# A change to a kernel

A Trainium2 kernel in raw Bass. Each change is traced through the code before it is run; then its result is given, and at the end why.

## The inputs

From the reference program:

~~~python
D_MODEL = 1024
BATCH = 1
SEQ = 512
DEPTH = 1
CHUNK = 64
QBLK = 128
N_HEADS_A = 4
HEAD_DIM_A = 64
V_DIM_A = 2 * HEAD_DIM_A
ATTN_WIDTH = N_HEADS_A * V_DIM_A
CONV_WIDTH = D_MODEL // 2
CONV_K = 31
N_REL_BUCKETS = 32
REL_MAX_DIST = 128
N_GROUPS = 8
EXPERTS_PER_GROUP = 8
N_EXPERTS = N_GROUPS * EXPERTS_PER_GROUP
TOP_K = 2
D_EXPERT = D_MODEL // 2
MOE_BLK = 128
EPS = 1e-6
Q_COLS = N_HEADS_A * 2 * HEAD_DIM_A
K_COLS = N_HEADS_A * 2 * HEAD_DIM_A
V_COLS = ATTN_WIDTH
GLU_COLS = 2 * CONV_WIDTH
GATE_COLS = 2 * D_MODEL
IN_COLS = Q_COLS + K_COLS + V_COLS + GLU_COLS + GATE_COLS
kernel_name = "hybrid_diffattn_conformer_hmoe_block"
_drawn_inputs = setup_inputs
def setup_inputs(seed: int = 0) -> dict:
    key = jax.random.key(seed)
    ks = jax.random.split(key, 26)
    def nrm(k, shape, scale):
        return jax.random.normal(k, shape, jnp.float32) * scale
    L, D = DEPTH, D_MODEL
    return {
        "x": nrm(ks[0], (BATCH, SEQ, D), 1.0),
        "w_in": nrm(ks[1], (L, D, IN_COLS), D ** -0.5),
        "lambda_q1": nrm(ks[2], (L, HEAD_DIM_A), 0.1),
        "lambda_k1": nrm(ks[3], (L, HEAD_DIM_A), 0.1),
        "lambda_q2": nrm(ks[4], (L, HEAD_DIM_A), 0.1),
        "lambda_k2": nrm(ks[5], (L, HEAD_DIM_A), 0.1),
        "g_subln": 1.0 + nrm(ks[6], (L, V_DIM_A), 0.02),
        "rel_bias": nrm(ks[7], (N_REL_BUCKETS, N_HEADS_A), 0.2),
        "w_attn_up": nrm(ks[8], (L, ATTN_WIDTH, D), ATTN_WIDTH ** -0.5),
        "w_dw": nrm(ks[9], (L, CONV_K, CONV_WIDTH), CONV_K ** -0.5),
        "b_dw": nrm(ks[10], (L, CONV_WIDTH), 0.02),
        "g_conv_ln": 1.0 + nrm(ks[11], (L, CONV_WIDTH), 0.02),
        "b_conv_ln": nrm(ks[12], (L, CONV_WIDTH), 0.02),
        "w_conv_pw2": nrm(ks[13], (L, CONV_WIDTH, D), CONV_WIDTH ** -0.5),
        "b_conv_pw2": nrm(ks[14], (L, D), 0.02),
        "w_out": nrm(ks[15], (L, D, D), D ** -0.5),
        "g_mix": 1.0 + nrm(ks[16], (L, D), 0.02),
        "g_ffn": 1.0 + nrm(ks[17], (L, D), 0.02),
        "w_router_group": nrm(ks[18], (L, D, N_GROUPS), D ** -0.5),
        "b_router_group": nrm(ks[19], (L, N_GROUPS), 0.01),
        "w_router_expert": nrm(ks[20], (L, D, N_EXPERTS), D ** -0.5),
        "b_router_expert": nrm(ks[21], (L, N_EXPERTS), 0.01),
        "w_exp_gate": nrm(ks[22], (L, N_EXPERTS, D, D_EXPERT), D ** -0.5),
        "w_exp_up": nrm(ks[23], (L, N_EXPERTS, D, D_EXPERT), D ** -0.5),
        "w_exp_down": nrm(ks[24], (L, N_EXPERTS, D_EXPERT, D), D_EXPERT ** -0.5),
        "g_final": 1.0 + nrm(ks[25], (D,), 0.02),
    }
def setup_inputs(seed=0):
    import zlib
    import numpy as np
    out = dict(_drawn_inputs(seed))
    spreads = {}
    factors = {'g_subln': 10.534,
     'g_conv_ln': 13.082,
     'b_conv_ln': 13.62,
     'b_conv_pw2': 10.194,
     'b_router_group': 25.118,
     'b_router_expert': 30.363,
     'g_final': 7.924,
     'lambda_k2': 2.728,
     'g_ffn': 5.582}
    for name, (base, spread) in spreads.items():
        noise = np.random.default_rng([zlib.crc32(name.encode()), seed]).standard_normal(out[name].shape)
        drawn = base * np.exp(spread * noise) if base else spread * noise
        out[name] = __import__('jax').numpy.asarray(drawn.astype(out[name].dtype))
    for name, factor in factors.items():
        out[name] = (out[name] * factor).astype(out[name].dtype)
    return out
~~~

## The kernel

This version passes the check below. Parts that the changes do not touch are left out, as marked.

~~~python
import math
from contextlib import ExitStack
import numpy as np
import concourse.bass as bass
from concourse import mybir
F32 = mybir.dt.float32
I32 = mybir.dt.int32
U32 = mybir.dt.uint32
F32R = mybir.dt.float32r
ALU = mybir.AluOpType
ACT = mybir.ActivationFunctionType
X = mybir.AxisListType.X
P = 128
SEQ, D = 512, 1024
T = SEQ // P
KD = D // P
CHUNK = 64
HEADS, HD, VD = 4, 64, 128
CW = 512
KC = CW // P
TAPS = 31
EARLY = (18, 10, 5)
BUCKETS, MAX_DIST = 32, 128
GROUPS, EPG = 8, 8
NE = GROUPS * EPG
DE = 512
BLK = 64
# ... lines 28 to 30 left out
NW = 512
# ... lines 32 to 37 left out
VEC, NVEC = {}, 0
for _n, _r in VEC_ROWS:
    VEC[_n] = NVEC
    NVEC += _r
CONST = {}
# ... lines 43 to 48 left out
def constants():
# ... lines 50 to 72 left out
    large = exact + (np.log(nf / np.float32(exact)) / np.float32(math.log(MAX_DIST / exact))
                     * np.float32(exact)).astype(np.int32)
    bucket = np.where(rel > 0, BUCKETS // 2, 0) + np.where(n < exact, n, np.minimum(large, 2 * exact - 1))
    put("bucket", np.arange(BUCKETS)[:, None] == bucket[None])
    return c
GLU = [("glu_b", 0), ("glu_a", 0), ("glu_b", 1), ("glu_b", 2), ("glu_a", 1), ("glu_b", 3), ("glu_a", 2), ("glu_a", 3)]
def plan():
    tiles = [("vec", 0)]
    tiles += [("xT", c) for c in range(KD)]
    tiles += GLU + [("strip", h) for h in range(HEADS)]
    tiles += [("q", m) for m in range(HEADS)] + [("k", m) for m in range(HEADS)]
    tiles += [("v", t) for t in range(T)]
    for m in range(2 * KD):
        tiles.append(("gate", m))
        if m == 5:
# ... lines 88 to 96 stand in the diff
            tiles += [("hT", 2 * t - 2), ("hT", 2 * t - 1)]
    tiles += [("hT", 2 * T - 2), ("hT", 2 * T - 1)]
# ... lines 99 to 101 left out
CHUNKS = ["glu_b", "glu_a", "q", "k", "v", "g0", "g1", "g2", "g3", "pw2", "up", "o0", "o1"]
LAST_TILE = {"glu_b": ("glu_b", 3), "glu_a": ("glu_a", 3), "q": ("q", 3), "k": ("k", 3), "v": ("v", 3),
             "g0": ("gate", 3), "g1": ("gate", 7), "g2": ("gate", 11), "g3": ("gate", 15),
             "pw2": ("yc", KD - 1), "up": ("ya", KD - 1), "o0": ("out", 6), "o1": ("out", 7)}
PLACE = {"glu_b": 0, "glu_a": 1, "q": 0, "k": 1, "v": 0, "g0": 1, "g1": 0, "g2": 1, "g3": 0,
         "pw2": 1, "up": 2, "o0": 0, "o1": 1}
NRING = 3
PIECES = GLU + [(name, j) for name in CHUNKS[2:9] for j in range(4)]
PIECE_TILE = [("v", T - 1) if name == "v" else
              ("gate", 4 * int(name[1]) + j) if name[0] == "g" and name[1:].isdigit() else (name, j)
              for name, j in PIECES]
BY_SCALAR = 24
def place_user(n):
# ... lines 115 to 117 left out
def conv_groups():
    done, groups = [0] * KC, []
    def take(n, upto):
        group = []
        for _ in range(n):
            c = min(range(upto), key=lambda i: done[i])
            group.append((done[c], c))
            done[c] += 1
        groups.append(group)
    for m in range(KC - 1):
        take(EARLY[m], m + 1)
    take(KC * TAPS - sum(EARLY), KC)
    return groups
CONV = conv_groups()
CONV_AT = {op: n for n, op in enumerate(op for group in CONV for op in group)}
def block_kernel(nc, a, out):
# ... lines 134 to 137 left out
    with ExitStack() as ctx:
        def sb(name, shape, dt=F32):
            return ctx.enter_context(nc.sbuf_tensor("sb_" + name, shape, dt))
# ... lines 141 to 146 left out
        def sem(name):
            return ctx.enter_context(nc.semaphore(name))
        consts = sb("consts", [P, NCONST])
        x, x_r = overlaid("x", [P, T, D])
        h2_sb, hT = overlaid("hT", [P, KD, SEQ])
# ... lines 152 to 154 left out
        pad = sb("pad", [P, KC, SEQ + TAPS - 1])
        conv = sb("conv", [P, KC, SEQ])
        strip = sb("strip", [P, HEADS, SEQ])
# ... lines 158 to 165 left out
        vec = sb("vec", [P, NVEC])
        taps = sb("taps", [P, KC, TAPS])
        def const(name, rows=P):
            at, w = CONST[name]
            return consts[0:rows, at:at + w]
        ident = const("ident")
# ... lines 172 to 174 left out
        dense_r = weights_r[:, 0:6, :, :].rearrange("p a b c -> p (a b c)")
        gates = dense[:, 0:16 * SEQ].rearrange("p (m s) -> p m s", s=SEQ)
        w_high = {name: ring_r[:, 2, :, :] for name in CHUNKS[:9]}
        w_high["v"] = dense_r[:, 8 * SEQ:16 * SEQ].rearrange("p (c n) -> p c n", n=NW)
        def high_of(n):
            at = (n % 4) * P
            return w_high[PIECES[n][0]][:, :, at:at + P]
        qT = dense[:, 16 * SEQ:20 * SEQ].rearrange("p (m s) -> p m s", s=SEQ)
        kT = dense[:, 20 * SEQ:24 * SEQ].rearrange("p (m s) -> p m s", s=SEQ)
        w_low = {name: ring_r[:, PLACE[name], :, :] for name in CHUNKS[:9]}
        hT_low = x_r[:, :, :].rearrange("p t d -> p (t d)").rearrange("p (c s) -> p c s", s=SEQ)
        xn = dense[:, 0:T * D].rearrange("p (t d) -> p t d", t=T)
        sig_b = scratch[:, 0:2048].rearrange("p (m s) -> p m s", s=SEQ)
# ... lines 188 to 194 stand in the diff
        rows_sb = scratch[:, 768:1280]
# ... lines 196 to 229 left out
        ps_s = ps("scores", [P, 2, 512])
        ps_t = ps("aT", [P, 512])
        ps_o = ps("o", [P, 512])
        ps_oT = ps("oT", [P, P])
        conv_sum = [ps_s[:, 0, :], ps_s[:, 1, :], ps_t[:, :], ps_o[:, :]]
        ps_gu, ps_rows, ps_hTb = bank
        ps_actT = ps_t
        ps_y, ps_slots = ps_s[:, 0, :], ps_s[:, 1, :]
        in_const, in_small, in_bcast = sem("in_const"), sem("in_small"), sem("in_bcast")
# ... lines 239 to 241 left out
        bias_out, in_strip = sem("bias_out"), sem("in_strip")
        tile_done = sem("tile_done")
# ... lines 244 to 248 left out
        eps_set, conv_step, var_step = sem("eps_set"), sem("conv_step"), sem("var_step")
        vec_ready, hT_high = sem("vec_ready"), sem("hT_high")
        high_s, high_g, w_split = sem("high_s"), sem("high_g"), sem("w_split")
        rb_done, rb_ready = sem("rb_done"), sem("rb_ready")
        lam_sum, lam_exp = sem("lam_sum"), sem("lam_exp")
        pad_zero = sem("pad_zero")
# ... lines 255 to 262 stand in the diff
        x2_sq, x2_rms = sem("x2_sq"), sem("x2_rms")
# ... lines 264 to 283 left out
        def cols(n):
            col[0] += n
            assert col[0] <= 512
# ... lines 287 to 294 stand in the diff
        dest = cols(2 * T)
        small_i = sb("small_i", [P, MAXB], I32)
        count_i = sb("count_i", [1, 1], I32)
# ... lines 298 to 304 stand in the diff
        w_in = ap("w_in")[0].rearrange("(c p) n -> p c n", p=P)
        OQ, OK, OV, OG = 0, 512, 1024, 1536
# ... lines 307 to 310 left out
        for j in range(4):
            at = OG + 2 * CW + j * NW
# ... lines 313 to 321 left out
        def chunk(name):
            i = PLACE[name]
            if name in ("up", "pw2"):
                return ring[:, i, :, :].rearrange("p (c h) n -> p c (h n)", c=KC)
            return ring[:, i, :, :]
        def chunk_ready(eng, name):
            before = [c for c in CHUNKS[:CHUNKS.index(name)] if PLACE[c] == PLACE[name]]
            eng.wait_ge(in_ring[PLACE[name]], 16 * (len(before) + 1))
        def tile_ready(eng, kind, m):
            eng.wait_ge(tile_done, AT[kind, m] + 1)
        def copied(kind, m):
            return bank_out[AT[kind, m] % NBANK]
        def tile_out(eng, kind, m):
            eng.wait_ge(copied(kind, m), AT[kind, m] // NBANK + 1)
        def bank_of(kind, m):
            return bank[AT[kind, m] % NBANK]
        STEPS = HEADS * T
        block = ctx.enter_context(nc.Block())
        @block.sync
        def _(sp):
# ... lines 342 to 411 left out
            for t in range(T):
                dst = dense[:, t * 2048:(t + 1) * 2048]
# ... lines 414 to 420 left out
        def _(pool):
            pool.memset(pad[:, :, 0:TAPS - 1], 0.0).then_inc(pad_zero, 1)
            pool.memset(tick[:, 0:2], 0.0).then_inc(tick_set, 1)
            pool.wait_ge(tick_set, 1)
            def split(n):
                name, j = PIECES[n]
                raw = chunk(name)[:, :, j * P:(j + 1) * P]
                high = high_of(n)
                if n < BY_SCALAR:
                    pool.wait_ge(high_s, n + 1)
                else:
                    chunk_ready(pool, name)
                    tile_ready(pool, *place_user(n))
                    pool.tensor_copy(high, raw).then_inc(high_g, 1)
                    pool.wait_ge(high_g, n + 1 - BY_SCALAR)
                pool.tensor_tensor(w_low[name][:, :, j * P:(j + 1) * P], raw, high.bitcast(F32), ALU.subtract).then_inc(w_split, 1)
            for n in range(len(PIECES)):
                split(n)
                if n == 2:
                    pool.wait_ge(rb_ready, 2)
                    pool.dma_start(bias_dram, scratch[0:HEADS, 0:5 * P]).then_inc(bias_out, 16)
# ... lines 442 to 474 left out
        def _(act_e):
            n_link = [0]
            def link(ins):
                n_link[0] += 1
                ins.then_inc(link_s, 1)
                act_e.wait_ge(link_s, n_link[0])
            act_e.dma_start(consts[:, :], ap("consts")).then_inc(in_const, 16)
            at = 0
# ... lines 483 to 492 left out
            for t in range(T):
                act_e.wait_ge(x_sq, t + 1)
                act_e.activation(rms[:, t:t + 1], ssq[:, t:t + 1], ACT.Sqrt, bias=eps_col).then_inc(x_rms, 1)
            act_e.wait_ge(rb_done, 1)
            act_e.activation(scratch[0:HEADS, 0:512], ps_s[0:HEADS, 0, :], ACT.Copy).then_inc(rb_ready, 1)
            act_e.activation(scratch[0:HEADS, 512:640], ps_s[0:HEADS, 1, 0:P], ACT.Copy).then_inc(rb_ready, 1)
            def high_part(n):
                name, j = PIECES[n]
                chunk_ready(act_e, name)
                if place_user(n):
                    tile_ready(act_e, *place_user(n))
                act_e.activation(high_of(n), chunk(name)[:, :, j * P:(j + 1) * P], ACT.Copy).then_inc(high_s, 1)
            act_e.wait_ge(vec_ready, 1)
            for c in range(KD):
                tile_ready(act_e, "xT", c)
                act_e.activation(hT[:, c, :], bank_of("xT", c)[:, :], ACT.Copy,
                                 scale=vec[:, VEC["g_mix"] + c:VEC["g_mix"] + c + 1]).then_inc(hT_high, 1)
                if c == 5:
                    high_part(0)
            for n in range(1, 4):
                high_part(n)
            act_e.wait_ge(bias_out, 16)
            for n, (name, m) in enumerate(GLU):
                if name == "glu_b":
                    tile_ready(act_e, "glu_b", m)
                    act_e.activation(sig_b[:, m, :], bank_of("glu_b", m)[:, :], ACT.Sigmoid)\
                        .then_inc(copied("glu_b", m), 1)
                high_part(4 + n)
            act_e.wait_ge(lam_sum, 2)
            act_e.activation(lam_e, lam_dot, ACT.Exp).then_inc(lam_exp, 1)
            for m in range(HEADS):
                tile_ready(act_e, "q", m)
                act_e.activation(qT[:, m, :], bank_of("q", m)[:, :], ACT.Copy, scale=HD ** -0.5)\
                    .then_inc(copied("q", m), 1)
                high_part(12 + m)
            for m in range(HEADS):
                tile_ready(act_e, "k", m)
                act_e.activation(kT[:, m, :], bank_of("k", m)[:, :], ACT.Copy).then_inc(copied("k", m), 1)
                for n in range(16, 20) if m == 0 else ():
                    high_part(n)
            for t in range(T):
                tile_ready(act_e, "v", t)
                act_e.activation(v_sb[:, t, :], bank_of("v", t)[:, :], ACT.Copy).then_inc(copied("v", t), 1)
                for n in range(20, 24) if t == 0 else ():
                    high_part(n)
            def exps(s):
                act_e.wait_ge(max_ready, s + 1)
                n = P * (s % T + 1)
# ... lines 541 to 567 stand in the diff
                    for c in range(KC):
                        act_e.wait_ge(xc_ready, c + 1)
                        if c >= 2:
# ... lines 571 to 588 stand in the diff
                    act_e.activation(gates[:, g, :], gates[:, g, :], ACT.Sigmoid).then_inc(gate_ready, 1)
            def copy_h2T(t):
                tile_ready(act_e, "hT", 2 * t + 1)
                act_e.activation(h2T(t)[:, 4:8, :], bank_of("hT", 2 * t + 1)[:, :].rearrange("p (c s) -> p c s", s=P),
                                 ACT.Copy).then_inc(copied("hT", 2 * t + 1), 1)
            for t in range(T):
                tile_out(act_e, "out", 2 * t)
                tile_out(act_e, "out", 2 * t + 1)
                act_e.activation(h2[:, t, :], x[:, t, :], ACT.Square, scale=D ** -0.5,
                                 accum_out=ssq2[:, t:t + 1]).then_inc(x2_sq, 1)
# ... lines 599 to 632 left out
        def _(dve):
            n_link = [0]
            def link(ins):
                n_link[0] += 1
                ins.then_inc(link_v, 1)
                dve.wait_ge(link_v, n_link[0])
# ... lines 639 to 652 left out
            tile_ready(dve, "vec", 0)
            link(dve.tensor_copy(vec[:, :], bank_of("vec", 0)[:, 0:NVEC]))
            dve.tensor_scalar(gsub, vec[:, VEC["g_sub"]:VEC["g_sub"] + 1], 1.0 - LAM_INIT, None, ALU.mult)\
                .then_inc(vec_ready, 1)
            dve.tensor_copy(taps[:, :, :], bank_of("vec", 0)[:, P:P + KC * 32].rearrange("p (c k) -> p c k", k=32)[:, :, 0:TAPS])\
                .then_inc(copied("vec", 0), 1)
            for c in range(KD):
                dve.wait_ge(hT_high, c + 1)
                dve.scalar_tensor_tensor(out=hT_low[:, c, :], in0=bank_of("xT", c)[:, :],
                                         scalar=vec[:, VEC["g_mix"] + c:VEC["g_mix"] + c + 1], in1=hT[:, c, :].bitcast(F32),
                                         op0=ALU.mult, op1=ALU.subtract).then_inc(copied("xT", c), 1)
            dve.wait_ge(in_bcast, 64)
            for j in range(2):
                dve.tensor_tensor_reduce(out=lam_in[:, 2 * j, :], in0=lam_in[:, 2 * j, :], in1=lam_in[:, 2 * j + 1, :],
                                         scale=1.0, scalar=0.0, op0=ALU.mult, op1=ALU.add,
                                         accum_out=lam_dot[:, j:j + 1]).then_inc(lam_sum, 1)
            def conv_products(group):
                for k, c in group:
                    if k:
                        dst = conv[:, c, :] if k == TAPS - 1 else conv_sum[c]
                        dve.wait_ge(conv_step, CONV_AT[k - 1, c] + 1)
                        dve.scalar_tensor_tensor(out=dst, in0=pad[:, c, k:k + SEQ], scalar=taps[:, c, k:k + 1],
                                                 in1=conv_sum[c], op0=ALU.mult, op1=ALU.add).then_inc(conv_step, 1)
                    else:
                        tile_out(dve, "glu_a", c)
                        dve.tensor_scalar(conv_sum[c], pad[:, c, 0:SEQ], taps[:, c, 0:1],
                                          vec[:, VEC["b_dw"] + c:VEC["b_dw"] + c + 1], ALU.mult, ALU.add)\
                            .then_inc(conv_step, 1)
            dve.wait_ge(rb_ready, 2)
            dve.wait_ge(pad_zero, 1)
            for m in range(KC):
                tile_ready(dve, "glu_a", m)
                tile_out(dve, "glu_b", m)
                dve.tensor_tensor(pad[:, m, TAPS - 1:], bank_of("glu_a", m)[:, :], sig_b[:, m, :], ALU.mult)\
                    .then_inc(copied("glu_a", m), 1)
                if m < KC - 1:
                    conv_products(CONV[m])
            for h in range(HEADS):
                tile_ready(dve, "strip", h)
                dst = bank_of("strip", h)
                link(dve.tensor_copy(strip[:, h, 0:3 * P], dst[:, 0:3 * P]))
                dve.tensor_tensor(strip[:, h, 3 * P:4 * P], dst[:, 3 * P:4 * P], const("mask"), ALU.add)\
                    .then_inc(copied("strip", h), 1)
            dve.wait_ge(lam_exp, 1)
            link(dve.tensor_tensor(neg_lam, lam_e[:, 1:2], lam_e[:, 0:1], ALU.subtract))
            link(dve.tensor_scalar(neg_lam, neg_lam, -LAM_INIT, None, ALU.add))
            conv_products(CONV[KC - 1])
            for h in range(HEADS):
                tile_out(dve, "strip", h)
            def add_bias(s):
                h, i = s // T, s % T
                n = P * (i + 1)
                dve.wait_ge(scores_done, s + 1)
                if s >= 2:
                    dve.wait_ge(a_ready, s - 1)
                link(dve.tensor_tensor(
                    s_sb[:, s % 2, :, 0:n], ps_s[:, :, 0:n],
                    strip[:, h, SEQ - n:SEQ].unsqueeze(1).to_broadcast([P, 2, n]), ALU.add))
                dve.tensor_reduce(nmax[:, 2 * (s % 2):2 * (s % 2) + 2], s_sb[:, s % 2, :, 0:n], X, ALU.max, negate=True)\
# ... lines 712 to 743 stand in the diff
                        .then_inc(copied("mean", 0), 1)
                    tile_out(dve, "mean", 0)
                    for c in range(KC):
                        dve.tensor_tensor(conv[:, c, :], conv[:, c, :], ln[:, :], ALU.add).then_inc(xc_ready, 1)
# ... lines 748 to 750 left out
                if 10 <= s < 10 + KC:
# ... lines 752 to 761 stand in the diff
                dve.scalar_tensor_tensor(out=gates[:, m + KD, :], in0=bank_of("yc", m)[:, :],
# ... lines 763 to 771 stand in the diff
                    .then_inc(copied("ya", m), 1)
                tile_out(dve, "yc", m)
                tile_out(dve, "ya", m)
                dve.tensor_tensor(gates[:, m, :], gates[:, m, :], gates[:, m + KD, :], ALU.add).then_inc(merged, 1)
            def copy_h2T(t):
                tile_ready(dve, "hT", 2 * t)
                dve.tensor_copy(h2T(t)[:, 0:4, :], bank_of("hT", 2 * t)[:, :].rearrange("p (c s) -> p c s", s=P))\
                    .then_inc(copied("hT", 2 * t), 1)
# ... lines 780 to 937 left out
        def _(pe):
            mm = pe.matmul
            def open_tile(kind, m):
                n = AT[kind, m]
                if n >= NBANK:
                    pe.wait_ge(bank_out[n % NBANK], n // NBANK)
                return bank[n % NBANK]
            def columns(kind, m, name, j, src):
                dst = open_tile(kind, m)
                w = chunk(name)
                k = src.shape[1]
                for c in range(k):
                    last = mm(dst[:, :], w[:, c, j * P:(j + 1) * P], src[:, c, :], start=c == 0, stop=c == k - 1)
                last.then_inc(tile_done, 1)
            def split_columns(kind, m, n):
                dst = open_tile(kind, m)
                name, j = PIECES[n]
                pe.wait_ge(w_split, n + 1)
                low, high = w_low[name][:, :, j * P:(j + 1) * P], high_of(n)
                passes = [(high, hT), (low, hT), (high, hT_low)]
                for i, (w, rows) in enumerate(passes):
                    for c in range(KD):
                        last = mm(dst[:, :], w[:, c, :], rows[:, c, :],
                                  start=i + c == 0, stop=i == 2 and c == KD - 1)
                last.then_inc(tile_done, 1)
            pe.wait_ge(in_const, 16)
            pe.wait_ge(in_small, 16 * (len(VEC_ROWS) + 2))
            dst = open_tile("vec", 0)
# ... lines 966 to 970 left out
            at, w = CONST["bucket"]
# ... lines 972 to 975 left out
            for c in range(KD):
                dst = open_tile("xT", c)
                for t in range(T):
                    last = pe.transpose(dst[:, t * P:(t + 1) * P], xn[:, t, c * P:(c + 1) * P], ident)
                last.then_inc(tile_done, 1)
            for c in range(KD):
                tile_out(pe, "xT", c)
            for n, (name, m) in enumerate(GLU):
                split_columns(name, m, n)
            pe.wait_ge(in_strip, 16 * HEADS)
            for h in range(HEADS):
                dst = open_tile("strip", h)
                mm(dst[:, :], const("flip"), strip[:, h, :], start=True, stop=True).then_inc(tile_done, 1)
            for name in ("q", "k"):
                for m in range(KC):
                    split_columns(name, m, PIECES.index((name, m)))
            pe.wait_ge(w_split, PIECES.index(("v", 3)) + 1)
            for t in range(T):
                dst = open_tile("v", t)
                for i, (rows, w) in enumerate([(hT, w_high["v"]), (hT, w_low["v"]), (hT_low, w_high["v"])]):
# ... lines 996 to 998 left out
                last.then_inc(tile_done, 1)
            def scores(s):
                h, i = s // T, s % T
                tile_out(pe, "q", h)
                tile_out(pe, "k", h)
                if s:
                    pe.wait_ge(max_ready, s)
                else:
                    pe.wait_ge(conv_step, KC * TAPS)
                n = P * (i + 1)
                for m in range(2):
                    last = mm(ps_s[:, m, 0:n], qT[m * HD:(m + 1) * HD, h, i * P:(i + 1) * P],
                              kT[m * HD:(m + 1) * HD, h, 0:n], start=True, stop=True)
                last.then_inc(scores_done, 1)
            def transpose_a(s):
                pe.wait_ge(a_ready, s + 1)
# ... lines 1015 to 1019 left out
            def products(s):
# ... lines 1021 to 1039 stand in the diff
                    split_columns("gate", s, PIECES.index((f"g{s // 4}", s % 4)))
                if s == 5:
                    dst = open_tile("mean", 0)
                    for c in range(KC):
                        last = mm(dst[:, :], const("ones"), conv[:, c, :], start=c == 0, stop=c == KC - 1)
                    last.then_inc(tile_done, 1)
                if s == 8:
                    dst = open_tile("var", 0)
                    for c in range(KC):
                        pe.wait_ge(sq_ready, c + 1)
                        last = mm(dst[:, :], const("ones"), sq2[:, c % 2, :], start=c == 0, stop=c == KC - 1)
# ... lines 1051 to 1069 stand in the diff
                pe.wait_ge(h2_ready, t + 1)
                for half in range(2):
                    dst = open_tile("hT", 2 * t + half)
# ... lines 1073 to 1075 left out
                    last.then_inc(tile_done, 1)
# ... lines 1077 to 1086 left out
            for t in range(T):
                for half in range(2):
                    dst = open_tile("out", 2 * t + half)
# ... lines 1090 to 1200 left out
~~~

## The check

Each version is built for the chip and then run in the instruction-level simulator with its race detector on. The run must end, and the outputs must be finite and agree with the reference within bounds. A version can fail by a data race, a semaphore race, a deadlock, NaN or inf, wrong values, a read of memory that it has not written, or a refusal by the build. The simulator fills memory that was never written with NaN and refuses most reads of bytes that still belong to an earlier tile. The race detector takes semaphore waits and drains, with what follows from them, as order. Queue order serves between TensorE's matmuls and transposes, except in the row-tile case below; on another engine it does not order a compute instruction's write after an earlier compute instruction's read, whatever the distance. It also counts as data races, when nothing orders them, two engines on one PSUM bank and 32-partition quadrant, reads included; two matmuls from different row tiles of one tiling mode into one bank and quadrant; and two Pool instructions in which different Q7 cores both read or both write the same 16 partitions, the cores being counted from each operand's start partition. A wait on an engine's compute instruction covers its earlier compute instructions. Most reads of SBUF or PSUM bytes last written under another tensor's name are refused, padding included.

## Change 1, to the kernel above

~~~diff
--- before.py
+++ after.py
@@ -88,9 +88,9 @@
             tiles.append(("mean", 0))
         if m == 8:
             tiles.append(("var", 0))
-    tiles += [("yc", 0)]
+    tiles += [("yc", 0), ("yc", 1)] + [("oT", h) for h in range(HEADS)]
     for m in range(KD):
-        tiles += [("yc", m + 1)] * (m < KD - 1) + [("ya", m)]
+        tiles += [("yc", m + 2)] * (m < KD - 2) + [("ya", m)]
     for t in range(T):
         tiles += [("out", 2 * t), ("out", 2 * t + 1)]
         if t:
@@ -188,7 +188,8 @@
         s_sb = scratch[:, 0:2048].rearrange("p (b m s) -> p b m s", b=2, m=2)
         a_sb = scratch[:, 2048:3072].rearrange("p (b s) -> p b s", b=2)
         aT = scratch[:, 3072:4096].rearrange("p (b s) -> p b s", b=2)
-        oT = pad[:, :, 0:SEQ]
+        o_raw = pad[:, :, :].rearrange("p c s -> p (c s)")[:, 0:HEADS * T * VD].rearrange("p (s v) -> p s v", v=VD)
+        oT = h2_sb[:, 0:HEADS, :]
         h2 = h2_sb[:, :, :].rearrange("p c s -> p (c s)").rearrange("p (t d) -> p t d", t=T)
         onehot2 = scratch[:, 0:512].rearrange("p (t k s) -> p t k s", t=T, k=2)
         onehot = scratch[:, 512:768].rearrange("p (t s) -> p t s", t=T)
@@ -255,8 +256,8 @@
         scores_done = sem("scores_done")
         max_ready, exp_ready = sem("max_ready"), sem("exp_ready")
         a_ready, aT_done, aT_ready = sem("a_ready"), sem("aT_done"), sem("aT_ready")
-        o_done, o_sq, o_rms = sem("o_done"), sem("o_sq"), sem("o_rms")
-        on_ready, oT_done, oT_ready = sem("on_ready"), sem("oT_done"), sem("oT_ready")
+        o_done, o_copied, o_sq = sem("o_done"), sem("o_copied"), sem("o_sq")
+        o_mean, o_rms, on_ready = sem("o_mean"), sem("o_rms"), sem("on_ready")
         xc_ready, sq_ready = sem("xc_ready"), sem("sq_ready")
         ln_ready, u_ready = sem("ln_ready"), sem("u_ready")
         gate_ready, merged = sem("gate_ready"), sem("merged")
@@ -287,8 +288,8 @@
             return small[:, col[0] - n:col[0]]
         ssq, rms, rstd = cols(T), cols(T), cols(T)
         lam_dot, lam_e, neg_lam, gsub = cols(2), cols(2), cols(1), cols(1)
-        nmax, esum, erec = cols(4), cols(4), cols(4)
-        osq, orms, orstd = cols(2), cols(2), cols(2)
+        nmax, esum, eratio = cols(4), cols(2 * HEADS * T), cols(2)
+        osq, orms, orstd, esum_rec = cols(HEADS * T), cols(HEADS * T), cols(HEADS * T), cols(HEADS * T)
         ssq2, rms2, rstd2 = cols(T), cols(T), cols(T)
         ssq3, rms3, rstd3 = cols(T), cols(T), cols(T)
         wts = cols(2 * T)
@@ -298,7 +299,7 @@
         slots = sb("slots", [P, MAXB])
         idx = sb("idx", [P, 2], U32)
         tick = sb("tick", [1, 3])
-        onorm = sb("onorm", [P, 2, P])
+        osq_junk = sb("osq_junk", [P, 2, P])
         sq2 = sb("sq2", [P, 2, SEQ])
         ln = sb("ln", [P, SEQ])
         eps_col = small[:, 511:512]
@@ -541,27 +542,33 @@
                 for m in range(2):
                     j = 2 * (s % 2) + m
                     act_e.activation(s_sb[:, s % 2, m, 0:n], s_sb[:, s % 2, m, 0:n], ACT.Exp,
-                                     bias=nmax[:, j:j + 1], accum_out=esum[:, j:j + 1]).then_inc(exp_ready, 1)
+                                     bias=nmax[:, j:j + 1], accum_out=esum[:, 2 * s + m:2 * s + m + 1])\
+                        .then_inc(exp_ready, 1)
             def copy_aT(s):
                 act_e.wait_ge(aT_done, s + 1)
                 if s >= 2:
                     act_e.wait_ge(o_done, s - 1)
                 n = P * (s % T + 1)
                 act_e.activation(aT[:, s % 2, 0:n], ps_t[:, 0:n], ACT.Copy).then_inc(aT_ready, 1)
-            def square_o(s):
+            def keep_o(s):
                 act_e.wait_ge(o_done, s + 1)
+                act_e.activation(o_raw[:, s, :], ps_o[:, 0:P], ACT.Copy).then_inc(o_copied, 1)
                 if s >= 2:
-                    act_e.wait_ge(oT_done, s - 1)
-                    act_e.wait_ge(o_rms, s - 1)
-                link(act_e.activation(onorm[:, s % 2, :], ps_o[:, 0:P], ACT.Square,
-                                      scale=VD ** -0.5, accum_out=osq[:, s % 2:s % 2 + 1]))
-                act_e.activation(orms[:, s % 2:s % 2 + 1], osq[:, s % 2:s % 2 + 1], ACT.Sqrt,
-                                 bias=eps_col).then_inc(o_sq, 1)
-            for s in range(STEPS + 2):
-                if 1 <= s <= STEPS:
+                    act_e.wait_ge(o_sq, s - 1)
+                act_e.activation(osq_junk[:, s % 2, :], ps_o[:, 0:P], ACT.Square,
+                                 scale=VD ** -0.5, accum_out=osq[:, s:s + 1]).then_inc(o_sq, 1)
+            for s in range(STEPS + 1):
+                if s >= 1:
                     copy_aT(s - 1)
                 if s < STEPS:
                     exps(s)
+                if s == STEPS - 1:
+                    for c in range(KC):
+                        act_e.wait_ge(ln_ready, c + 1)
+                        act_e.activation(conv[:, c, :], conv[:, c, :], ACT.Silu,
+                                         scale=vec[:, VEC["g_ln"] + c:VEC["g_ln"] + c + 1],
+                                         bias=vec[:, VEC["b_ln"] + c:VEC["b_ln"] + c + 1]).then_inc(u_ready, 1)
+                if s < STEPS:
                     tile_ready(act_e, "gate", s)
                     act_e.activation(gates[:, s, :], bank_of("gate", s)[:, :], ACT.Copy).then_inc(copied("gate", s), 1)
                 if s == 7:
@@ -571,18 +578,14 @@
                             act_e.wait_ge(var_step, c - 1)
                         act_e.activation(sq2[:, c % 2, :], conv[:, c, :], ACT.Square, scale=CW ** -0.5)\
                             .then_inc(sq_ready, 1)
-                if s == 14:
-                    for c in range(KC):
-                        act_e.wait_ge(ln_ready, c + 1)
-                        act_e.activation(conv[:, c, :], conv[:, c, :], ACT.Silu,
-                                         scale=vec[:, VEC["g_ln"] + c:VEC["g_ln"] + c + 1],
-                                         bias=vec[:, VEC["b_ln"] + c:VEC["b_ln"] + c + 1]).then_inc(u_ready, 1)
                 if s == 9:
                     tile_ready(act_e, "var", 0)
                     act_e.activation(ln[:, :], bank_of("var", 0)[:, :], ACT.Sqrt, bias=eps_col)\
                         .then_inc(copied("var", 0), 1)
-                if 1 <= s <= STEPS:
-                    square_o(s - 1)
+                if s >= 1:
+                    keep_o(s - 1)
+            act_e.wait_ge(o_mean, 1)
+            act_e.activation(orms, osq, ACT.Sqrt, bias=eps_col).then_inc(o_rms, 1)
             for m in range(KD):
                 for g in (m + KD, m):
                     tile_out(act_e, "gate", g)
@@ -712,32 +715,35 @@
                     .then_inc(max_ready, 1)
             def combine(s):
                 n = P * (s % T + 1)
-                j = 2 * (s % 2)
+                b = s % 2
                 dve.wait_ge(exp_ready, 2 * s + 2)
-                link(dve.reciprocal(erec[:, j:j + 2], esum[:, j:j + 2]))
-                link(dve.tensor_tensor(erec[:, j + 1:j + 2], erec[:, j + 1:j + 2], neg_lam, ALU.mult))
-                link(dve.tensor_scalar(s_sb[:, s % 2, 1, 0:n], s_sb[:, s % 2, 1, 0:n], erec[:, j + 1:j + 2], None, ALU.mult))
+                link(dve.reciprocal(eratio[:, b:b + 1], esum[:, 2 * s + 1:2 * s + 2]))
+                link(dve.scalar_tensor_tensor(out=eratio[:, b:b + 1], in0=eratio[:, b:b + 1], scalar=esum[:, 2 * s:2 * s + 1],
+                                              in1=neg_lam, op0=ALU.mult, op1=ALU.mult))
                 if s >= 2:
                     dve.wait_ge(aT_done, s - 1)
-                dve.scalar_tensor_tensor(out=a_sb[:, s % 2, 0:n], in0=s_sb[:, s % 2, 0, 0:n], scalar=erec[:, j:j + 1],
-                                         in1=s_sb[:, s % 2, 1, 0:n], op0=ALU.mult, op1=ALU.add).then_inc(a_ready, 1)
-            def norm_o(s):
-                b = s % 2
-                dve.wait_ge(o_sq, s + 1)
-                link(dve.reciprocal(orstd[:, b:b + 1], orms[:, b:b + 1]))
-                if s >= 2:
-                    dve.wait_ge(oT_done, s - 1)
-                dve.tensor_scalar(onorm[:, b, :], ps_o[:, 0:P], orstd[:, b:b + 1], None, ALU.mult)\
-                    .then_inc(o_rms, 1)
-            def copy_oT(s):
-                h, i = s // T, s % T
-                dve.wait_ge(oT_done, s + 1)
-                dve.tensor_scalar(oT[:, h, i * P:(i + 1) * P], ps_oT[:, :], gsub, None, ALU.mult)\
-                    .then_inc(oT_ready, 1)
-            for s in range(STEPS + 2):
-                if s < STEPS:
-                    add_bias(s)
-                    combine(s)
+                dve.scalar_tensor_tensor(out=a_sb[:, b, 0:n], in0=s_sb[:, b, 1, 0:n], scalar=eratio[:, b:b + 1],
+                                         in1=s_sb[:, b, 0, 0:n], op0=ALU.mult, op1=ALU.add).then_inc(a_ready, 1)
+            def norm_o():
+                dve.wait_ge(exp_ready, 2 * STEPS)
+                link(dve.reciprocal(esum_rec, esum.rearrange("p (s m) -> p s m", m=2)[:, :, 0]))
+                dve.wait_ge(o_sq, STEPS)
+                link(dve.tensor_tensor(osq, osq, esum_rec, ALU.mult))
+                dve.tensor_tensor(osq, osq, esum_rec, ALU.mult).then_inc(o_mean, 1)
+                dve.wait_ge(o_rms, 1)
+                link(dve.reciprocal(orstd, orms))
+                link(dve.tensor_tensor(orstd, orstd, esum_rec, ALU.mult))
+                dve.wait_ge(o_copied, STEPS)
+                for s in range(STEPS):
+                    dve.tensor_scalar(o_raw[:, s, :], o_raw[:, s, :], orstd[:, s:s + 1], None, ALU.mult)\
+                        .then_inc(on_ready, 1)
+            def copy_oT(h):
+                tile_ready(dve, "oT", h)
+                dve.tensor_scalar(oT[:, h, :], bank_of("oT", h)[:, :], gsub, None, ALU.mult)\
+                    .then_inc(copied("oT", h), 1)
+            for s in range(STEPS):
+                add_bias(s)
+                combine(s)
                 if s == 6:
                     tile_ready(dve, "mean", 0)
                     dve.tensor_scalar(ln[:, :], bank_of("mean", 0)[:, :], -1.0 / CW, None, ALU.mult)\
@@ -752,10 +758,7 @@
                     c = s - 10
                     dve.wait_ge(sq_ready, c + 1)
                     dve.tensor_tensor(conv[:, c, :], conv[:, c, :], ln[:, :], ALU.mult).then_inc(ln_ready, 1)
-                if 1 <= s <= STEPS:
-                    norm_o(s - 1)
-                if s >= 2:
-                    copy_oT(s - 2)
+            norm_o()
             def gate_conv(m):
                 dve.wait_ge(gate_ready, 2 * m + 1)
                 tile_ready(dve, "yc", m)
@@ -763,9 +766,12 @@
                                          scalar=vec[:, VEC["b_pw2"] + m:VEC["b_pw2"] + m + 1],
                                          in1=gates[:, m + KD, :], op0=ALU.add, op1=ALU.mult).then_inc(copied("yc", m), 1)
             gate_conv(0)
+            gate_conv(1)
+            for h in range(HEADS):
+                copy_oT(h)
             for m in range(KD):
-                if m < KD - 1:
-                    gate_conv(m + 1)
+                if m < KD - 2:
+                    gate_conv(m + 2)
                 dve.wait_ge(gate_ready, 2 * m + 2)
                 tile_ready(dve, "ya", m)
                 dve.tensor_tensor(gates[:, m, :], bank_of("ya", m)[:, :], gates[:, m, :], ALU.mult)\
@@ -1021,19 +1027,14 @@
                 h, i = s // T, s % T
                 pe.wait_ge(aT_ready, s + 1)
                 if s:
-                    pe.wait_ge(o_rms, s)
+                    pe.wait_ge(o_sq, s)
                 for j in range(i + 1):
                     tile_out(pe, "v", j)
                     last = mm(ps_o[:, 0:P], aT[:, s % 2, j * P:(j + 1) * P],
                               v_sb[:, j, h * VD:(h + 1) * VD], start=j == 0, stop=j == i)
                 last.then_inc(o_done, 1)
-            def transpose_o(s):
-                pe.wait_ge(o_rms, s + 1)
-                if s:
-                    pe.wait_ge(oT_ready, s)
-                pe.transpose(ps_oT[:, :], onorm[:, s % 2, :], ident).then_inc(oT_done, 1)
-            for s in range(STEPS + 2):
-                if 1 <= s <= STEPS:
+            for s in range(STEPS + 1):
+                if s >= 1:
                     transpose_a(s - 1)
                 if s < STEPS:
                     scores(s)
@@ -1051,19 +1052,25 @@
                         if c < KC - 1:
                             last.then_inc(var_step, 1)
                     last.then_inc(tile_done, 1)
-                if s >= STEPS:
-                    pe.wait_ge(u_ready, KC)
-                    chunk_ready(pe, "pw2")
-                    columns("yc", s - STEPS, "pw2", s - STEPS, conv)
-                if 1 <= s <= STEPS:
+                if s >= 1:
                     products(s - 1)
-                if s >= 2:
-                    transpose_o(s - 2)
-            pe.wait_ge(oT_ready, STEPS)
+            pe.wait_ge(u_ready, KC)
+            chunk_ready(pe, "pw2")
+            columns("yc", 0, "pw2", 0, conv)
+            columns("yc", 1, "pw2", 1, conv)
+            for h in range(HEADS):
+                dst = open_tile("oT", h)
+                pe.wait_ge(on_ready, T * (h + 1))
+                for i in range(T):
+                    last = pe.transpose(dst[:, i * P:(i + 1) * P], o_raw[:, T * h + i, :], ident)
+                last.then_inc(tile_done, 1)
             chunk_ready(pe, "up")
             for m in range(KD):
-                if 2 <= m + 1 < KD:
-                    columns("yc", m + 1, "pw2", m + 1, conv)
+                if m < KD - 2:
+                    columns("yc", m + 2, "pw2", m + 2, conv)
+                if m == 0:
+                    for h in range(HEADS):
+                        tile_out(pe, "oT", h)
                 columns("ya", m, "up", m, oT)
             NR = GROUPS + NE
             def transpose_h2(t):
~~~

### Trace

1. Hunks in order.
   - `plan`: yc0, yc1, oT0 to oT3, then (yc m+2, ya m).
   - Views: `o_raw` is the first 2048 columns of `pad`; `oT` moves from `pad` to `h2_sb[:, 0:4, :]`.
   - Semaphores: `oT_done` and `oT_ready` go; `o_copied` and `o_mean` come.
   - Columns of `small`: `esum` 32, `eratio` 2, and four sets of 16. `onorm` becomes `osq_junk`.
   - ScalarE: `exps` writes a column per (s, m); `square_o` becomes `keep_o`; Silu moves from s=14 to s=15; one Sqrt follows the loop.
   - VectorE: unnormalised `combine`, `norm_o` once, `copy_oT(h)`, `gate_conv` two ahead.
   - TensorE: `products` waits `o_sq`; `transpose_o` goes; yc0, yc1, four oT tiles and a wait on them follow the loop.

2. Plan against issue. TensorE issues yc0, yc1, oT0..3, then m=0: yc2, ya0; m=5: yc7, ya5; m=6: ya6; m=7: ya7. The plan lists exactly that: `(m < KD - 2)` ends at m=5 with yc7. VectorE consumes gate_conv(0), gate_conv(1), oT0..3, then yc2, ya0, and so on, the same order. Each tile has one increment of its `copied`. `open_tile` makes tile n wait for tile n-3's copy (three banks, from `ps_gu, ps_rows, ps_hTb = bank`), so increments on one bank semaphore are serial even when ScalarE and VectorE alternate. `LAST_TILE` still names yc7 and ya7, each the last of its kind.

3. Could ya0's wait block? `tile_out(pe, "oT", h)` follows yc2. VectorE copies oT0..3 before it needs yc2, and those copies need only `tile_ready(dve, "oT", h)`. yc2 takes oT1's bank after that copy. No cycle here.

4. Attention loop.
   - s=0: scores(0) waits `conv_step` 124; add_bias(0), exps(0), combine(0) follow.
   - s=1: transpose_a(0) waits `a_ready` 1; copy_aT(0); scores(1) waits `max_ready` 1; products(0) waits `aT_ready` 1; keep_o(0) waits `o_done` 1.
   - s=8: products(7) waits `o_sq` 7, given by keep_o(6) in ScalarE's trip 7.
   - s=16: products(15) waits `o_sq` 15; keep_o(15) gives 16.
   VectorE stops at s=15 and waits `o_sq` 16 only in `norm_o`, after everything that trip 16 needs from it. The loop progresses.

5. Silu at s=15. It waits `ln_ready` 1 to 4, raised by VectorE in trips 10 to 13. Those trips need ScalarE's square (s=7) and var (s=9), which precede it. Gate 15's copy comes after Silu, and Silu needs nothing from it. TensorE asks for `u_ready` 4 only after its loop. Closed.

6. `ps_o` and `ps_t`. keep_o reads `ps_o` twice, Copy then Square; only Square raises `o_sq`. products(s) waits `o_sq` s, and a wait on an engine's compute instruction covers its earlier compute instructions, so the Copy is covered too. `ps_t`: transpose_a(s) is issued after products(s-1), which waited `aT_ready` s, so the ScalarE read is done. The Trainium skill's PSUM page warns that two engines on one bank and quadrant collide even on reads; no such overlap is left here, since VectorE no longer reads `ps_o` in this phase.

7. Does `o_raw` overwrite `pad` too early? keep_o(0) writes after `o_done`, behind scores(0)'s wait for all 124 `conv_step`. That covers the last VectorE read of `pad`, its writes, and through `pad_zero` the Pool memset. 542*4 = 2168 columns hold the 2048. The name stays `pad`: ScalarE writes block s, VectorE scales it after `o_copied` 16, TensorE reads block T*h+i after `on_ready` 4(h+1). For h=3 that is 16. Every byte read was written.

8. Does `oT` overwrite live `hT`? `hT` is last read by gate 15's matmuls, earlier on TensorE than the oT transposes whose `tile_done` VectorE waits for. Early readers on VectorE fed `hT_low`, upstream through the xT copies. `oT` is written and read as `h2_sb`; all four 512-column rows are filled before ya0. ScalarE's later Square into `h2` waits `tile_out(act_e, "out", ...)`, behind every ya matmul. It overwrites after the reads. Closed.

9. Same-engine hazards on VectorE. Queue order does not order a write after a read here. `eratio[:, b]` is rewritten at s while the `a_sb` instruction of s-2 read it: `add_bias(s)` waits `a_ready` s-1, which is that instruction. At s=2 the value is 1, correct. The same wait covers `s_sb`. The write of `a_sb[:, b]` waits `aT_done` s-1. Reciprocal and ratio are each linked. `nmax` is rewritten at s after combine(s-2) waited `exp_ready`, covering its ScalarE readers.

10. `norm_o`. `esum_rec` reads the even `esum` columns after `exp_ready` 32, linked. First `osq` product follows `o_sq` 16, linked; the second raises `o_mean`. ScalarE then writes `orms`; VectorE waits `o_rms` 1, links the reciprocal and the product. ScalarE's Sqrt reads `osq` and `eps_col`, all written. `osq_junk` slot reuse waits `o_sq` s-1. ScalarE reaches `o_mean` before its gate sigmoids, and VectorE reaches `gate_conv(0)` after `norm_o`, so neither waits on the other's later work.

11. Values. Before, a = p0/e0 - lam*p1/e1. Now a' = p0 + p1*(e0*neg_lam/e1) = e0*a. Then mean(o'^2)/e0^2 + eps is the old argument of the root, and `orstd` = (1/rms)/e0 gives o'/(e0*rms) = o/rms. Because `nmax` is subtracted, each sum is at least about 1, and at most 512 terms, so nothing overflows. `gsub` is per v-dimension, which lies on partitions after the transpose, as before.

12. Legality and space. The printed `cols` calls: 12 (ssq group), 6 (lambdas and gsub), 4+32+2+64 = 102, 24, 8, 8, total 160, far from 511 where `eps_col` sits; the assert allows 512. The strided `esum` view is [P,16] with step 2. `copy_oT` has one PSUM input. Four fp32 transposes of 128 columns fill one 2 KiB bank, one group each with nothing accumulating. `columns("ya", ..., oT)` keeps an [P,4,512] right operand. No new tile is allocated; `osq_junk` has `onorm`'s size.

13. Left out: the body of `overlaid`, the sync waits for "up", "pw2" and the expert weights, and later readers of these buffers. The diff leaves them as they were, and the printed lines show no use of a removed name.

14. Weighing. No fault was met. The riskiest new access is `oT` in the bytes of `hT`, closed by `tile_ready(dve, "oT", h)` behind gate 15 on TensorE; next is `o_raw` in `pad`, closed by `pe.wait_ge(conv_step, KC * TAPS)`. The forecast is a pass, with the remaining doubt in the unseen lines.

Verdict before the run: it passes the check (chance of passing: 88 in 100).

### Result

The version passed the check. It also gave the right result on a Trainium2 chip.

## Why change 1 passed

A near version failed with a data race:

~~~text
RaceCondition: Single-core race (core 0)
WRITE(sb_pad) without proper synchronization with prior op READ(sb_pad) which is DVE instruction #170, but this WRITE is only synchronized with DVE instructions through #169.
[cut]
~~~

From that version to this one (the hunks that bear on the fault; 12 others are left out):

~~~diff
--- before.py
+++ after.py
@@ -20,5 +20,5 @@
 KC = CW // P
 TAPS = 31
-EARLY, LATE_STEPS, LATE_OPS = 7, 3, 4
+EARLY = (18, 10, 5)
 BUCKETS, MAX_DIST = 32, 128
 GROUPS, EPG = 8, 8
@@ -126,9 +126,6 @@
         groups.append(group)
     for m in range(KC - 1):
-        take(EARLY, m + 1)
-    late = LATE_STEPS * LATE_OPS
-    take(KC * TAPS - EARLY * (KC - 1) - late, KC)
-    for _ in range(LATE_STEPS):
-        take(LATE_OPS, KC)
+        take(EARLY[m], m + 1)
+    take(KC * TAPS - sum(EARLY), KC)
     return groups
 CONV = conv_groups()
@@ -743,6 +744,4 @@
             for s in range(STEPS):
                 add_bias(s)
-                if s < LATE_STEPS:
-                    conv_products(CONV[KC + s])
                 combine(s)
                 if s == 6:
@@ -1011,5 +1011,5 @@
                     pe.wait_ge(max_ready, s)
                 else:
-                    pe.wait_ge(rb_ready, 2)
+                    pe.wait_ge(conv_step, KC * TAPS)
                 n = P * (i + 1)
                 for m in range(2):
@@ -1041,5 +1041,4 @@
                     split_columns("gate", s, PIECES.index((f"g{s // 4}", s % 4)))
                 if s == 5:
-                    pe.wait_ge(conv_step, KC * TAPS)
                     dst = open_tile("mean", 0)
                     for c in range(KC):
~~~

The riskiest move is putting the raw attention outputs over the convolution's padded input: `o_raw` is a view of `pad`, and ScalarE fills it with `act_e.activation(o_raw[:, s, :], ps_o[:, 0:P], ACT.Copy)` while `pad` was VectorE's source. The order comes from `scores(0)`: `pe.wait_ge(conv_step, KC * TAPS)` waits for all 4 × 31 = 124 products. `keep_o(0)` waits `o_done`, which descends from that, so every convolution read of `pad` on VectorE precedes the first overwrite.

In the near version `scores(0)` waited for `rb_ready` in place of `conv_step`, and `conv_products(CONV[KC + s])` ran between `add_bias(s)` and `combine(s)` for three steps. The full `conv_step` wait stood at s == 5, too late. The message says the `pad` write was ordered only through DVE #169, while #170 reads `pad`. Likely #169 is the `tensor_reduce` of `add_bias(1)`, known to ScalarE through `max_ready` in `exps(1)`, and #170 is the first late product of step 1; the message does not name them.

The rule is the check's: semaphore waits and what follows from them make the order. The passing version has no late groups and waits for all products first.

The trace in hindsight. The forecast was right. Step 7 decided it: it named `o_raw` in `pad` and closed it by "scores(0)'s wait for all 124 `conv_step`"; 4 × 31 is 124, and 2048 of the 4 × 542 = 2168 columns are used. Step 13 left the body of `overlaid` and the unprinted waits open, and step 8's claim about the later Square into `h2` leans on the left-out output phase. The pass settles those for the simulator, and the chip run gave the right result.

To carry over. When a buffer is reused for another engine's output, check that the writer's wait chain covers every read of the old contents, including reads deferred into later loop trips.
